# A change to a kernel

A Trainium2 kernel in Tile. Each change is traced through the code before it is run; then its result is given, and at the end why.

## The inputs

From the reference program:

~~~python
D_MODEL = 1024
BATCH = 1
SEQ = 512
DEPTH = 1
N_META = 16
D_RNN = 1280
RNN_BLOCK = 128
N_RNN_BLOCKS = D_RNN // RNN_BLOCK
RNN_CONV = 4
LRU_C = 8.0
RET_HEADS = 4
RET_DK = D_MODEL // RET_HEADS
RET_DV = 2 * RET_DK
RET_CHUNK = 128
ROPE_BASE = 10000.0
D_FF = 3 * D_MODEL
FFN_CONV = 3
EPS = 1e-6
IN_WIDTHS = (D_RNN, D_RNN, RET_HEADS * RET_DK, RET_HEADS * RET_DK,
             RET_HEADS * RET_DV, RET_HEADS * RET_DV, D_MODEL, D_MODEL)
D_IN = sum(IN_WIDTHS)
IN_SPLITS = tuple(sum(IN_WIDTHS[:i + 1]) for i in range(len(IN_WIDTHS) - 1))
kernel_name = 'hybrid_rglru_retention_convffn'
_drawn_inputs = setup_inputs
def setup_inputs(seed: int = 0) -> dict:
    key = jax.random.key(seed)
    ks = jax.random.split(key, 24)
    f32 = jnp.float32
    def nrm(k, shape, scale):
        return jax.random.normal(k, shape, f32) * scale
    u = jax.random.uniform(ks[10], (DEPTH, D_RNN), f32, 0.9, 0.999)
    a_base = u ** (1.0 / LRU_C)
    lru_lambda = jnp.log(a_base) - jnp.log1p(-a_base)
    return {
        'x': nrm(ks[0], (BATCH, SEQ, D_MODEL), 1.0),
        'meta_tokens': nrm(ks[1], (N_META, D_MODEL), 1.0),
        'norm_mix_g': 1.0 + nrm(ks[2], (DEPTH, D_MODEL), 0.01),
        'w_in': nrm(ks[3], (DEPTH, D_MODEL, D_IN), D_MODEL ** -0.5),
        'rnn_conv_w': nrm(ks[4], (DEPTH, RNN_CONV, D_RNN), RNN_CONV ** -0.5),
        'rnn_conv_b': nrm(ks[5], (DEPTH, D_RNN), 0.01),
        'rg_a_w': nrm(ks[6], (DEPTH, N_RNN_BLOCKS, RNN_BLOCK, RNN_BLOCK), RNN_BLOCK ** -0.5),
        'rg_a_b': nrm(ks[7], (DEPTH, D_RNN), 0.01),
        'rg_x_w': nrm(ks[8], (DEPTH, N_RNN_BLOCKS, RNN_BLOCK, RNN_BLOCK), RNN_BLOCK ** -0.5),
        'rg_x_b': nrm(ks[9], (DEPTH, D_RNN), 0.01),
        'lru_lambda': lru_lambda,
        'w_branch_rnn': nrm(ks[11], (DEPTH, D_RNN, D_MODEL), D_RNN ** -0.5),
        'w_branch_ret': nrm(ks[12], (DEPTH, RET_HEADS * RET_DV, D_MODEL), (RET_HEADS * RET_DV) ** -0.5),
        'w_out': nrm(ks[13], (DEPTH, D_MODEL, D_MODEL), D_MODEL ** -0.5),
        'norm_ffn_g': 1.0 + nrm(ks[14], (DEPTH, D_MODEL), 0.01),
        'w_up': nrm(ks[15], (DEPTH, D_MODEL, 2 * D_FF), D_MODEL ** -0.5),
        'ffn_conv_w': nrm(ks[16], (DEPTH, FFN_CONV, 2 * D_FF), FFN_CONV ** -0.5),
        'ffn_conv_b': nrm(ks[17], (DEPTH, 2 * D_FF), 0.01),
        'w_down': nrm(ks[18], (DEPTH, D_FF, D_MODEL), D_FF ** -0.5),
        'norm_final_g': 1.0 + nrm(ks[19], (D_MODEL,), 0.01),
    }
def setup_inputs(seed=0):
    import zlib
    import numpy as np
    out = dict(_drawn_inputs(seed))
    spreads = {}
    factors = {'norm_mix_g': 7.023,
     'rnn_conv_b': 3.202,
     'rg_a_b': 40.959,
     'rg_x_b': 33.898,
     'norm_ffn_g': 34.042,
     'ffn_conv_b': 33.389,
     'norm_final_g': 32.203}
    for name, (base, spread) in spreads.items():
        noise = np.random.default_rng([zlib.crc32(name.encode()), seed]).standard_normal(out[name].shape)
        drawn = base * np.exp(spread * noise) if base else spread * noise
        out[name] = __import__('jax').numpy.asarray(drawn.astype(out[name].dtype))
    for name, factor in factors.items():
        out[name] = (out[name] * factor).astype(out[name].dtype)
    return out
~~~

## The kernel

This version passes the check below. Parts that the changes do not touch are left out, as marked.

~~~python
from contextlib import ExitStack
import concourse.bass as bass
import concourse.tile as tile
from concourse import mybir
from concourse.masks import make_identity
from concourse._compat import with_exitstack
F32 = mybir.dt.float32
F16 = mybir.dt.float16
AF = mybir.ActivationFunctionType
ORDERED = {mybir.EngineType.PE, mybir.EngineType.Activation, mybir.EngineType.DVE}
ALU = mybir.AluOpType
P = 128
T = 528
NM = 16
SEQ = 512
D = 1024
KD = D // P
DR = 1280
NR = DR // P
# ... lines 20 to 23 left out
TQ = T - T0
# ... lines 25 to 37 left out
I0 = [max(T0, j0) for j0, _ in JB]
# ... lines 39 to 43 left out
def hybrid_block_kernel(ctx, tc, x, meta, norm_mix_g, w_in, conv_w, conv_b, rg_a_w, rg_a_b,
# ... lines 45 to 47 left out
    const = ctx.enter_context(tc.tile_pool(name="const", bufs=1))
    xp = ctx.enter_context(tc.tile_pool(name="xp", bufs=4))
    pieces = ctx.enter_context(tc.tile_pool(name="pieces", bufs=46))
    wraw = ctx.enter_context(tc.tile_pool(name="wraw", bufs=2))
    wsp = ctx.enter_context(tc.tile_pool(name="wsp", bufs=10))
    work = ctx.enter_context(tc.tile_pool(name="work", bufs=8))
    small = ctx.enter_context(tc.tile_pool(name="small", bufs=4))
    psum = {}
    def psum_layout(**pools):
        if "scope" in psum:
            psum["scope"].close()
        psum["scope"] = ExitStack()
        for nm, bufs in pools.items():
            psum[nm] = psum["scope"].enter_context(tc.tile_pool(
                name="psum_" + nm, bufs=bufs, space=bass.MemoryType.PSUM, reuse_waits="tile"))
    def acc(name):
        return psum["acc"].tile([P, 2, 512], F32, name=name, tag="acc")
    def bank(name):
        return psum["bank"].tile([P, 512], F32, name=name, tag="bank")
    psum_layout(acc=3, bank=2)
# ... lines 68 to 71 left out
    def wtile(name):
        return work.tile([P, T], F32, name=name, tag="w")
    def split(hi, lo, src, s):
        nc.scalar.activation(hi, src, AF.Copy, scale=s)
        nc.vector.scalar_tensor_tensor(lo, src, s, hi, op0=ALU.mult, op1=ALU.subtract)
    last_load = [None]
    def load(dst, src):
        if last_load[0] is None:
            last_load[0] = nc.sync.dma_start(dst, src)
        else:
            with tc.issue_after(last_load[0].ins):
                last_load[0] = nc.sync.dma_start(dst, src)
    def kmaj(w, k0, nk, c0, ncol):
        return w[k0 * P:(k0 + nk) * P, c0:c0 + ncol].rearrange("(k p) c -> p k c", p=P)
    units = []
    def unit(nk, ncol, parts, fast=False):
        units.append((nk, ncol, parts, fast))
# ... lines 89 to 101 left out
    u_v, u_gr = {}, {}
    def add_v(h):
        u_v[h] = [unit(4, 512, [(0, 0, kmaj(w_in, 4 * a, 4, o_v + 512 * h, 512))]) for a in range(2)]
    def add_gr(h):
        u_gr[h] = [unit(8, 256, [(0, 0, kmaj(w_in, 0, 8, o_gr + 512 * h + 256 * a, 256))], fast=True)
# ... lines 107 to 114 left out
    u_gr[3] = []
    u_ga, u_gb, u_ba, u_bb = [], [], [], []
    def add_ba():
        u_ba.append(unit(10, P, [(0, 0, kmaj(w_brnn, 0, 10, P * len(u_ba), P))]))
    def add_gate(us, o):
        us.append(unit(8, 256, [(0, 0, kmaj(w_in, 0, 8, o + 256 * len(us), 256))], fast=True))
    def add_bb():
        i = len(u_bb) // 2
        for g in range(2):
            rows = w_bret[8 * P * g:8 * P * (g + 1)].rearrange("(i j p) c -> p j i c", i=4, j=2)
            u_bb.append(unit(8, 256, [(4 * j, 0, rows[:, j, :, 256 * i:256 * i + 256]) for j in range(2)], fast=True))
    for i in range(2):
        add_gate(u_ga, o_ga)
        add_ba()
        add_gate(u_gr[3], o_gr + 1536)
        add_ba()
    add_gate(u_ga, o_ga)
    add_ba()
    add_ba()
    for i in range(4):
        add_gate(u_gb, o_gb)
        add_bb()
        if i == 0:
            add_gate(u_ga, o_ga)
        if i < 2:
            add_ba()
    u_out = [unit(2, 1024, [(0, 0, kmaj(w_out, 2 * a, 2, 0, 1024))]) for a in range(4)]
# ... lines 142 to 150 left out
    wviews = []
    loaded = []
    def unit_load(cuts=1):
        nk, ncol, parts, fast = units[len(loaded)]
        raw = wraw.tile([P, 2048], F32, name="raw")
        n = nk * ncol
        rv = raw[:, :n].rearrange("p (k c) -> p k c", k=nk)
        for k0, c0, ap in parts:
            load(rv[:, k0:k0 + ap.shape[1], c0:c0 + ap.shape[2]], ap)
        loaded.append(len(loaded))
        if fast:
            return fast_steps(rv, nk // 2, ncol // 2)
        hk = nk // 2
        hn = hk * ncol
        tiles = []
        def step(i, c):
            def run():
                if c == 0:
# ... lines 169 to 175 stand in the diff
        tiles = []
        top, low = slice(0, bk), slice(bk, 2 * bk)
        left, right = slice(0, bc), slice(bc, 2 * bc)
        def cut(rows, cols):
            def run():
                t = wsp.tile([P, 2, 1024], F16, name="wt")
                src = rv[:, rows, cols]
                n = bk * src.shape[2]
                tv = [t[:, a, :n].rearrange("p (k c) -> p k c", k=bk) for a in range(2)]
                tiles.append(tv)
                split(tv[0], tv[1], src, SW)
            return run
        def sums():
            pair = rv[:, top].rearrange("p k (h c) -> p h k c", h=2)
# ... lines 190 to 220 stand in the diff
    def tick(n=1):
        for _ in range(n):
            if done[0] == len(steps):
                if len(loaded) == len(units):
# ... lines 225 to 231 stand in the diff
    nc.vector.memset(eps_t, EPS)
    grow = wsp.tile([P, D], F32, name="grow", tag="wt")
    nc.scalar.dma_start(grow[0:1], norm_mix_g[None, :])
    sq_t = const.tile([P, 1], F32, name="sq_t")
    nc.scalar.activation(sq_t, eps_t, AF.Sqrt)
    ident = const.tile([P, P], F32, name="ident")
    make_identity(nc, ident)
    ones = const.tile([P, P], F32, name="ones")
    nc.vector.memset(ones, 1.0)
    vt1 = const.tile([P, P], F32, name="vt1")
    vt2 = const.tile([P, 144], F32, name="vt2")
    xh = xslot([P, KD, T + 3], F16, "xh")
    xl = xslot([P, KD, T + 3], F16, "xl")
# ... lines 245 to 247 left out
    same = work.tile([P, T], F32, name="same", tag="w")
    nc.gpsimd.memset(same[:, 0:P], 1.0)
    for base, mult, step in ((0, 1, -8), (7, -1, 8)):
        nc.gpsimd.affine_select(out=same[:, 0:P], in_=same[:, 0:P], compare_op=ALU.is_ge, fill=0.0, base=base,
# ... lines 252 to 254 left out
    nc.gpsimd.affine_select(out=pick[0:8, 0:P], in_=pick[0:8, 0:P], compare_op=ALU.not_equal, fill=1.0, base=0,
# ... lines 256 to 258 left out
    def rms_scale(src, rows, name):
        junk = work.tile([P, D], F16, name="junk", tag="w")
        ss = small.tile([P, 1], F32, name="ss")
        nc.scalar.activation(junk[:rows], src, AF.Square, accum_out=ss[:rows])
# ... lines 263 to 267 left out
    def norm_rows(src, rows, g_bc, xn):
        rs = rms_scale(src, rows, "n")
        for a in range(2):
            nc.vector.scalar_tensor_tensor(xn[a][:rows], src[:, a * 512:(a + 1) * 512], rs[:rows], g_bc[a][:rows],
                                           op0=ALU.mult, op1=ALU.mult)
    def norm_transpose(rows, xhd, xld, s, xn):
        for a in range(2):
            pv = bank("ptr").rearrange("p (b c) -> p b c", c=P)
            for k in range(4):
                nc.tensor.transpose(pv[:, k, :rows], xn[a][:rows, k * P:(k + 1) * P], ident[:rows, :rows])
            sl = slice(4 * a, 4 * a + 4)
# ... lines 279 to 293 left out
    SPLIT = ((0, 0), (0, 1), (1, 0))
# ... lines 295 to 298 left out
    def project(ps, w, col, src, halves, nk):
        for k in range(nk):
            for aw, ax in SPLIT:
                for hf, (c0, n) in enumerate(halves):
                    nc.tensor.matmul(ps[:, hf, :n], w(aw, k, col, P), src(ax, k, c0, n),
                                     start=k == 0 and (aw, ax) == (0, 0), stop=k == nk - 1 and aw == 1)
# ... lines 305 to 308 left out
    def project_half(ps, w, col, src, halves, hf):
        c0, n = halves[hf]
        for k in range(KD):
            for aw, ax in SPLIT:
                nc.tensor.matmul(ps[:, hf, :n], w(aw, k, col, P), src(ax, k, c0, n),
                                 start=k == 0 and (aw, ax) == (0, 0), stop=k == KD - 1 and aw == 1)
    early = {}
    def first_half(n):
        if n > 0:
            early[n] = acc("ps")
        ps = early[n]
        u, col = u_ur[n]
        project_half(ps, wviews[u], col, xf, HR, 0)
# ... lines 322 to 328 left out
    def first_transpose(i, banks):
        xn = xn_t.pop(i)
        c0 = 3 + NM + P * i
# ... lines 332 to 337 left out
        def finish(*half):
            for a in half:
                sl = slice(4 * a, 4 * a + 4)
                split(xh[:, sl, c0:c0 + P], xl[:, sl, c0:c0 + P], pvs[a], S_XN)
        return finish
    warm = work.tile([P, 512], F16, name="warm", tag="w")
    nc.vector.memset(warm, 0.0)
    early[0] = acc("ps")
    def keep_warm(n):
        for _ in range(n):
            nc.tensor.matmul(early[0][:, 0], warm[:, 0:P], warm, start=True, stop=True)
    order = ExitStack()
    order.enter_context(tc.manual_schedule(engines=ORDERED))
    def ptr_banks():
        return [bank("ptr") for _ in range(2)]
    keep_warm(3)
    pg = acc("pg")
# ... lines 355 to 362 left out
    nc.tensor.matmul(pmeta[:, 0:P], pick[0:8, 0:P], gm, start=True, stop=True)
    finish0(0)
    finish0(1)
    pt1 = acc("pt1")
    finish1 = first_transpose(1, [pt1[:, 0], pt1[:, 1]])
    ssm = small.tile([P, 4], F32, name="ssm")
    nc.scalar.activation(xmeta[:, 2 * P:3 * P], xm, AF.Square, accum_out=ssm[:, 0:1])
    nc.tensor.matmul(pmeta[:, 2 * P:2 * P + 1], same[:, 0:P], ssm[:, 0:1], start=True, stop=True)
    nc.scalar.activation(ssm[:, 1:2], pmeta[:, 2 * P:2 * P + 1], AF.Sqrt, scale=1.0 / D, bias=eps_t)
    nc.vector.reciprocal(ssm[:, 2:3], ssm[:, 1:2])
    nc.vector.scalar_tensor_tensor(xm, xm, ssm[:, 2:3], pmeta[:, 0:P], op0=ALU.mult, op1=ALU.mult)
# ... lines 374 to 381 stand in the diff
    first_step()
    finish1(1)
    first_rows(2, rms_scale(token_rows(2), P, "n"))
    first_half(0)
    for i in range(2):
        first_step()
    finish2 = first_transpose(2, ptr_banks())
    finish2(0, 1)
    first_rows(3, rms_scale(token_rows(3), P, "n"))
    first_half(1)
    queue(unit_load(2))
# ... lines 393 to 411 left out
    pt = bank("ptv")
# ... lines 413 to 417 left out
    gfT = const.tile([P, KD], F32, name="gfT")
# ... lines 419 to 428 left out
    def load_gates(nm):
        src = {"a": rg_a_w, "x": rg_x_w}[nm]
        raw = wraw.tile([P, 2048], F32, name="raw")
        load(raw[:, :DR].rearrange("p (n j) -> p n j", n=NR), src.rearrange("n i j -> i n j"))
        gw[nm] = ([piece([P, 2, 512], F16, "gw") for _ in range(3)], raw)
    def split_gates(nm):
        wt, raw = gw[nm]
# ... lines 436 to 438 left out
    def conv_product(n):
        u, col = u_ur[n]
        if n in early:
            ps = early.pop(n)
            project_half(ps, get(u), col, xf, HR, 1)
        else:
            ps = acc("ps")
            project(ps, get(u), col, xf, HR, KD)
        return ps
    def conv_taps(n, ps):
        xv = part(half_x, n)[:, :].rearrange("p (a b) -> p a b", a=2)
        nc.scalar.activation(xv, ps[:, :, 3:267], AF.Identity, scale=cwr[:, 30 + n:31 + n], bias=b_conv[:, n:n + 1])
        for j in (2, 1, 0):
            nc.vector.scalar_tensor_tensor(xv, ps[:, :, j:j + 264], cwr[:, 10 * j + n:10 * j + n + 1], xv,
                                           op0=ALU.mult, op1=ALU.add)
# ... lines 454 to 457 left out
    def rnn_gates(n):
        xs = xr_split.pop(n)
        xr = part(half_x, n)
        gi = wtile("gi")
        for nm, bias, dst in (("a", b_a, part(half_r, n)), ("x", b_x, gi)):
            ps = acc("ps")
            wt = gw[nm][0][n // 4]
            project(ps, lambda a, k, c0, m: wt[:, a, n % 4 * P:n % 4 * P + P], 0, x_of(xs[:, 0], xs[:, 1]),
                    [(0, 264), (264, 264)], 1)
            nc.scalar.activation(dst.rearrange("p (a b) -> p a b", a=2), ps[:, :, :264], AF.Sigmoid,
# ... lines 468 to 471 left out
    def rnn_decay(n):
        r, t = part(half_r, n), part(half_t, n)
        nc.scalar.activation(r, r, AF.Exp, scale=cneg[:, n:n + 1])
        a2 = wtile("a2")
        nc.vector.tensor_mul(a2, r, r)
        nc.vector.scalar_tensor_tensor(t, a2, 1.0, t, op0=ALU.add, op1=ALU.mult)
    def rnn_scan(n):
# ... lines 479 to 481 left out
        nc.vector.tensor_tensor_scan(xr, r, t, 0.0, op0=ALU.mult, op1=ALU.add)
# ... lines 483 to 485 left out
    for n in range(NR):
        ps = conv_product(n)
        if n == 0:
            split_gates("a")
        if n >= LAG:
            tick(2 if n in (6, 8) else 1)
            rnn_gates(n - LAG)
        conv_taps(n, ps)
        if n < 2:
            tick()
        if n == 2:
# ... lines 497 to 499 left out
            psum_layout(acc=4)
# ... lines 501 to 503 left out
    sp = const.tile([P, 8, NR], F32, name="sp")
# ... lines 505 to 516 left out
    nc.vector.scalar_tensor_tensor(sp[:, 7], sp[:, 6], 2.0, sp[:, 0], op0=ALU.mult, op1=ALU.add)
    cneg = const.tile([P, NR], F32, name="cneg")
    cpos = const.tile([P, NR], F32, name="cpos")
    nc.vector.tensor_scalar_mul(cneg, sp[:, 7], -8.0)
    nc.vector.tensor_scalar_mul(cpos, sp[:, 7], 8.0)
    ahead[0] = 6
    SPREAD = ((rnn_tanh, 2, 0), (rnn_decay, 3, 0), (rnn_tanh, 4, 5), (rnn_decay, 5, 5), (rnn_scan, 7, 0), (rnn_scan, 9, 5))
    for n in range(NR):
        ps = acc("ps")
        u, col = u_ug[n // 2], (n % 2) * P
        project(ps, get(u), col, xf, HQ, KD)
        tick()
        nc.scalar.activation(part(gate_g, n)[:, :TQ].rearrange("p (a b) -> p a b", a=2), ps[:, :, :257],
                             AF.Gelu_apprx_tanh, scale=1.0 / (SW * S_XN))
        if n < LAG:
            rnn_gates(NR - LAG + n)
# ... lines 533 to 537 left out
    def branch_a(n):
        g = gate_g.pop(n)[:, :TQ]
        nc.vector.tensor_mul(g, g, half_x.pop(n)[:, T0:])
        oa[n] = piece([P, 2, TQ], F16, "oa")
        split(oa[n][:, 0], oa[n][:, 1], g, S_OA)
    order.close()
# ... lines 544 to 547 left out
    def rotary(u, dst, halves, n, c0, s):
        wv = get(u)
        pp = []
        for m in range(2):
            ps = acc("ps")
            project(ps, wv, m * P, xf, halves, KD)
            tick()
# ... lines 555 to 559 left out
        for m in range(2):
            t1, t2 = wtile("t1"), wtile("t2")
# ... lines 562 to 565 left out
            nc.vector.tensor_tensor(t1[:, :n], t1[:, :n], t2[:, :n], op=ALU.subtract if m == 0 else ALU.add)
# ... lines 567 to 569 left out
    for h in range(HEADS):
        t = [[piece([P, 2, T], F16, f"qk{h}{i}{m}") for m in range(2)] for i in range(2)]
        qk.append(t)
        rotary(u_q[h], t[0], HQ, TQ, T0, S_QK / (SW * S_XN))
# ... lines 574 to 587 left out
    def scores(h):
# ... lines 589 to 594 left out
        def group(pieces):
            ps = acc("ps")
            for bank, b, c0, n in pieces:
                j0 = JB[b][0]
                i = 0
                for m in range(2):
                    for kk, qq in ((0, 0), (0, 1), (1, 0)):
                        kv = k[m][:, kk, j0:j0 + P] if b < 4 else krep[:, m, kk]
                        nc.tensor.matmul(ps[:, bank, :n], kv,
# ... lines 604 to 606 left out
            for bank, b, c0, n in pieces:
                dc = I0[b] - JB[b][0] + c0
                f = wtile("sf")
                nc.vector.scalar_tensor_tensor(f[:, :n], ps[:, bank, :n], S_S / (S_QK * S_QK),
# ... lines 611 to 618 left out
    xlast = const.tile([P, KD, 2, NM], F16, name="xlast")
# ... lines 620 to 623 left out
    def make_forms(g):
# ... lines 625 to 627 left out
        ks = slice(2 * g, 2 * g + 2)
        t = {}
        for i in range(2):
            for j in range(2):
                v = t[i, j] = wtile("xt")[:, :TQ].rearrange("p (k c) -> p k c", k=2)
                k0, (c0, n) = 4 * j + 2 * g, HQ[i]
                nc.vector.tensor_tensor(v, xh[:, k0:k0 + 2, c0:c0 + n], xl[:, k0:k0 + 2, c0:c0 + n], op=ALU.add)
        a11, a12, a21, a22 = t[0, 0], t[0, 1], t[1, 0], t[1, 1]
        nc.vector.tensor_tensor(a22, a22, a21, op=ALU.subtract)
        nc.vector.tensor_tensor(a21, a11, a21, op=ALU.subtract)
        nc.vector.tensor_tensor(a12, a11, a12, op=ALU.subtract)
        nc.vector.tensor_tensor(a12, a12, a22, op=ALU.add)
        nc.vector.scalar_tensor_tensor(a11, a22, -1.0, a11, op0=ALU.mult, op1=ALU.subtract)
        for i, v in enumerate((a12, a22, a11, a21)):
            xs = x_form_t[i // 2]
            split(xs[:, 2 * (i % 2), ks], xs[:, 2 * (i % 2) + 1, ks], v, 1.0)
    def x_forms(nm, a, k):
        if nm[0] == "A":
            c0, n = HQ[int(nm[1]) - 1]
# ... lines 647 to 653 stand in the diff
                for aw, ax in SPLIT:
                    nc.tensor.matmul(ps[:, :257], ws[k // 4](wf, aw, k % 4), src(xf_, ax, k),
                                     start=first and k == 0 and (aw, ax) == (0, 0), stop=k == last_k and aw == 1,
# ... lines 657 to 691 stand in the diff
        vt = []
        wa, wb = get(u_v[h][0]), get(u_v[h][1])
        for b, (j0, nb) in enumerate(JB):
            if b % 2 == 0:
                ps = acc("ps")
            pb = ps[:, b % 2]
            vt.append(piece([P, 2, 512], F16, f"v{h}"))
            i = 0
            if b == 4:
                for r, wr in enumerate((wa, wb)):
                    for a in range(2):
                        for g in range(4):
                            m = 2 * NM if a == 0 else NM
                            xs = xlast[:, 4 * r + g].rearrange("p a t -> p (a t)")
                            nc.tensor.matmul(pb[32 * g:32 * g + m], xs[:, :m], wr(a, g, 0, 512),
                                             start=r == 0 and a == 0, stop=r == 1 and a == 1,
                                             tile_position=(0, 32 * g))
                split(vt[b][:, 0], vt[b][:, 1], pb, S_V / (SW * S_XN))
                continue
            for k in range(KD):
                w = wa if k < 4 else wb
                for ax, aw in SPLIT:
                    nc.tensor.matmul(pb, xf(ax, k, XF + j0, nb), w(aw, k % 4, 0, 512), start=i == 0, stop=i == 23)
                    i += 1
# ... lines 716 to 721 stand in the diff
        ssum = rstd[h] = wtile("ssum")
        for d in range(4):
            ps = acc("ps")
            for hf in range(2):
                lo_i, hi_i = T0 + 257 * hf, T0 + 257 * (hf + 1)
                todo = []
                for b in range(5):
                    s0 = max(I0[b], lo_i)
                    if s0 < hi_i:
                        for va, sa in SPLIT:
                            todo.append((b, s0, va, sa))
# ... lines 733 to 739 left out
            sq = ssum if d == 0 else wtile("sq")
            nc.scalar.activation(sq[:, :TQ].rearrange("p (a b) -> p a b", a=2), pv, AF.Square, scale=un)
            if d > 0:
                nc.vector.tensor_add(ssum[:, :TQ], ssum[:, :TQ], sq[:, :TQ])
            yield
    def head_norm(h):
        ssum = rstd[h]
        ps = acc("ps")
        for hf in range(2):
            nc.tensor.matmul(ps[:, hf, :257], ones, ssum[:, hf * 257:(hf + 1) * 257], start=True, stop=True)
        rt = work.tile([P, T], F32, name="rt", tag="rt", bufs=1)
        nc.scalar.activation(rt[:, :TQ].rearrange("p (a b) -> p a b", a=2), ps[:, :, :257], AF.Sqrt,
                             scale=1.0 / 512.0, bias=eps_t)
        nc.vector.reciprocal(rt[:, :TQ], rt[:, :TQ])
        rstd[h] = rt
    def gate_unit(h, i):
        ot = oraw[h]
        def finish(j, g):
# ... lines 758 to 764 stand in the diff
        nc.vector.tensor_tensor(d[:, :TQ], t0, t1, op=ALU.subtract)
        nc.vector.tensor_tensor(y[:, h0], t0[:, h0], t0[:, h1], op=ALU.subtract)
        nc.vector.tensor_tensor(y[:, h1], d[:, h0], d[:, h1], op=ALU.subtract)
        nc.vector.tensor_tensor(d[:, h0], t0[:, h0], d[:, h1], op=ALU.subtract)
        if i == 0:
            ob_a11.append(piece([P, 2, TQ], F16, "ob11"))
        a11 = ob_a11[h]
        split(a11[:, 0, 257 * i:257 * i + 257], a11[:, 1, 257 * i:257 * i + 257], t0[:, h0], S_OB)
        at = {"A11": (a11, 257 * i)}
        for src, s, nms in ((t1, S_OB, ("A12", "A22")), (y, S_OB, ("F7", "F3")), (d, -S_OB, ("F6", "F5"))):
            t = piece([P, 2, TQ], F16, "ob")
            split(t[:, 0], t[:, 1], src[:, :TQ], s)
            at.update({nm: (t, 257 * n) for n, nm in enumerate(nms)})
        ob.append(at)
    def scale_head(h, i):
        for d in (2 * i, 2 * i + 1):
            nc.vector.tensor_mul(oraw[h][d], oraw[h][d], rstd[h][:, :TQ])
    def gated(h):
# ... lines 783 to 804 stand in the diff
    scores(1)
    scores(2)
    make_forms(1)
# ... lines 808 to 814 stand in the diff
    values(2)
    gated(1)
    values(3)
    gated(2)
    mx, mix_a, sig = {}, [], {}
    HH = [(0, 257), (257, 257)]
    def oa_of(a, k, c0, n):
        return oa[k][:, a, c0:c0 + n]
    def ob_form(nm, a, k):
# ... lines 824 to 834 stand in the diff
        def finish(j, g):
            c = 2 * i + j
            sig.pop(c)
            m = mix_a[c]
            nc.vector.tensor_add(m, m, g[:, :TQ])
# ... lines 840 to 849 stand in the diff
        m = piece([P, TQ], F32, "m")
# ... lines 851 to 867 stand in the diff
        mix_first(2 * i, ps)
# ... lines 869 to 875 stand in the diff
        ps = branch(u_ba, oa_of, NR)
        mix_first(2 * i + 1, ps)
# ... lines 878 to 903 stand in the diff
    h2 = [h2p[i // 2][:, i % 2] for i in range(4)]
    for i in range(4):
        nc.sync.dma_start(h2[i], x2[i * P:(i + 1) * P])
    gffn = pair("gffn")
    halo_x = pair("halo_x")
    for a in range(2):
# ... lines 910 to 916 stand in the diff
            nc.tensor.transpose(ps[:, 1, 2 * c:2 * c + 2], halo_x[c // 4][0:2, c % 4 * P:(c % 4 + 1) * P], ident[0:2, 0:2])
        return ps
# ... lines 919 to 925 stand in the diff
        hs = small.tile([P, 4, KD, 2], F32, name="hs", bufs=1)
        po = ps[:, 0, :4 * KD].rearrange("p (c a t) -> p c a t", a=2, t=2)
        nc.vector.tensor_copy(hs[:, 0], ps[:, 1, :2 * KD].rearrange("p (c t) -> p c t", t=2))
        for a in range(2):
            nc.vector.scalar_tensor_tensor(hs[:, 0], po[:, :, a], 1.0 / (SW * S_MX), hs[:, 0],
                                           op0=ALU.mult, op1=ALU.add)
        nc.vector.tensor_mul(hs[:, 1], hs[:, 0], hs[:, 0])
        return hs
    def halo_finish(hs):
        ps = acc("ps")
        nc.tensor.matmul(ps[:, 0, :2 * KD], ones, hs[:, 1].rearrange("p c t -> p (c t)"), start=True, stop=True)
        ss = small.tile([P, 3, 2], F32, name="hss", bufs=1)
        nc.vector.reduce_sum(ss[:, 0], ps[:, 0, :2 * KD].rearrange("p (c t) -> p t c", t=2),
                             axis=mybir.AxisListType.X)
        nc.scalar.activation(ss[:, 1], ss[:, 0], AF.Sqrt, scale=1.0 / D, bias=eps_t)
        nc.vector.reciprocal(ss[:, 2], ss[:, 1])
        for t in range(2):
# ... lines 943 to 962 stand in the diff
        with tc.high_priority():
            norm_rows(h2[i], P, gffn, xn)
        return xn, halo
# ... lines 966 to 972 stand in the diff
        if i == 1:
            hs = halo_sum(halo)
        out_norm(i - 1, xns[i - 1])
        tick()
        if i == 2:
            halo_finish(hs)
    ahead[0] = 6
    x2f = x_of(x2h, x2l)
    HU = [(0, 258), (256, 258)]
    acts = []
    early = {}
    for ch, (u, col) in enumerate(((u_up[0][0], 0), (u_up[0][0], P), (u_up[0][1], 0))):
        wv = get(u)
        early[ch if ch < 2 else KF] = ps = acc("ps")
        project_half(ps, wv, col, x2f, HU, 0)
    with tc.high_priority():
        out_norm(3, xns[3])
    halves = slice(0, 256), slice(256, 512)
    def act_forms(j, vals):
        (h1, h2_), (t0, t1) = halves, vals
        d, y = gates_t("d"), gates_t("y")
        nc.vector.tensor_tensor(d[:, :SEQ], t0[:, :SEQ], t1[:, :SEQ], op=ALU.subtract)
        nc.vector.tensor_tensor(y[:, h1], t0[:, h1], t0[:, h2_], op=ALU.subtract)
        nc.vector.tensor_tensor(y[:, h2_], d[:, h1], d[:, h2_], op=ALU.subtract)
        nc.vector.tensor_tensor(d[:, h1], t0[:, h1], d[:, h2_], op=ALU.subtract)
# ... lines 998 to 1000 left out
        split(a11[:, 0], a11[:, 1], t0[:, h1], S_ACT)
        at = {"A11": (a11, 0)}
        if j >= 10:
# ... lines 1004 to 1007 left out
            at["A21"] = (a21, 0)
        for src, s, nms in ((t1, S_ACT, ("A12", "A22")), (y, S_ACT, ("F7", "F3")), (d, -S_ACT, ("F6", "F5"))):
            t = piece([P, 2, SEQ], F16, "act")
            split(t[:, 0], t[:, 1], src[:, :SEQ], s)
            at.update({nm: (t, 256 * i) for i, nm in enumerate(nms)})
        acts.append(at)
# ... lines 1014 to 1016 left out
    def up_conv(wv, col, ch):
        if ch in early:
            ps = early.pop(ch)
            project_half(ps, wv, col, x2f, HU, 1)
        else:
            ps = acc("ps")
            project(ps, wv, col, x2f, HU, KD)
# ... lines 1024 to 1026 left out
        for j in (1, 0):
            nc.vector.scalar_tensor_tensor(vv_, ps[:, :, j:j + 256], vt2[:, 48 * j + ch:48 * j + ch + 1], vv_,
                                           op0=ALU.mult, op1=ALU.add)
        return cv
    for j in range(12):
        if j == 9:
            ahead[0] = 8
        wg, wu = get(u_up[j][0]), get(u_up[j][1])
        gates = []
        for m in range(2):
# ... lines 1037 to 1039 left out
            tick()
        vals = []
        for m in range(2):
            f = 2 * j + m
            if f == 1:
                psum_layout(acc=4)
            if f == KF - 1:
                psum_layout(bank=6, acc=1)
# ... lines 1048 to 1050 left out
            tick()
        act_forms(j, vals)
    ahead[0] = 9
    gfin = xslot([P, D], F32, "gfin")
    nc.sync.dma_start(gfin, norm_final_g.partition_broadcast(P))
    PRODUCTS = (("P1", "A11", "B11"), ("P6", "F6", "T2"), ("P7", "F7", "T3"), ("P4", "A22", "T4"),
                ("P5", "F5", "T1"), ("P2", "A12", "B21"), ("P3", "F3", "B22"))
# ... lines 1058 to 1060 left out
    sums = small.tile([P, 4, 4], F32, name="sums", bufs=1)
    def down_product(pd, q, xf_, wf, tt, last):
        w = wviews[u_dn[q]]
        for i in range(2):
            t, c0 = acts[2 * (q % 6) + i][xf_]
            for ax, aw in SPLIT:
                nc.tensor.matmul(pd[:, 256 * tt:256 * tt + 256], t[:, ax, c0 + tt * P:c0 + tt * P + P], w(wf, aw, i),
                                 start=q % 6 == 0 and tt == 0 and i == 0 and (ax, aw) == (0, 0),
                                 stop=q % 6 == last and i == 1 and ax == 1, skip_group_check=True)
    def down_plain(pc, tt):
        w = wviews[u_dn[11]]
        n = 0
        for half in range(2):
            for b in range(2):
                t, c0 = acts[10 + b]["A%d%d" % (tt // 2 + 1, half + 1)]
                for ax, aw in SPLIT:
                    nc.tensor.matmul(pc, t[:, ax, c0 + tt % 2 * P:c0 + tt % 2 * P + P], w(aw, 2 * half + b, 0, 512),
                                     start=n == 0, stop=n == 11)
                    n += 1
    def square(tt, cols, n):
        junk = work.tile([P, 512], F32, name="junk", tag="w")
        nc.scalar.activation(junk[:, :256], h2[tt][:, cols], AF.Square, accum_out=sums[:, tt, n:n + 1])
    def add(i, cols, src, s):
        dst = h2p[i][:, :, cols]
        nc.vector.scalar_tensor_tensor(dst, src.rearrange("p (t c) -> p t c", c=256), s, dst, op0=ALU.mult, op1=ALU.add)
    def total(a, b, name):
        t = work.tile([P, 512], F32, name=name, tag="w")
        nc.vector.tensor_tensor(t, a, b, op=ALU.add)
        return t
    def combine(pd, left, right):
        e1 = work.tile([P, 512], F32, name="e1", tag="w")
        nc.scalar.activation(e1, pd["P1"], AF.Copy)
        yield
        s2 = total(pd["P6"], e1, "s2")
        yield
        s3 = total(pd["P7"], s2, "s3")
        add(1, left, s3, un)
        yield
        add(1, left, pd["P4"], un)
        yield
        s7 = total(pd["P5"], s3, "s7")
        add(1, right, s7, -un)
        s4 = total(pd["P5"], s2, "s4")
        add(0, right, s4, -un)
        yield
        add(0, left, e1, un)
        add(0, left, pd["P2"], un)
        yield
        add(0, right, pd["P3"], -un)
        yield
    def products():
        pd = {nm: bank(nm) for nm, _, _ in PRODUCTS[:6]}
        p3 = acc("P3")
# ... lines 1114 to 1116 left out
    for q in range(6):
        get(u_dn[q])
        run = combine(pd, slice(0, 256), slice(512, 768))
        for nm, xf_, wf in PRODUCTS:
            for tt in range(2):
                down_product(pd[nm], q, xf_, wf, tt, 5)
            tick()
            if q == 5:
                next(run)
    for tt in range(4):
        junk = work.tile([P, 512], F32, name="junk", tag="w")
        nc.scalar.activation(junk.rearrange("p (a b) -> p a b", a=2),
                             h2[tt].rearrange("p (a b) -> p a b", a=2)[:, :, 0:256],
                             AF.Square, accum_out=sums[:, tt, 0:1])
# ... lines 1131 to 1133 left out
    for tt in range(4):
        weigh(tt, 0)
        nc.vector.tensor_scalar(sums[:, tt, 1:2], sums[:, tt, 0:1], inv_d, EPS, op0=ALU.mult, op1=ALU.add)
    pd = products()
    run = combine(pd, slice(256, 512), slice(768, 1024))
    for q in range(6, 11):
        get(u_dn[q])
        for nm, xf_, wf in PRODUCTS:
            for tt in range(2):
                down_product(pd[nm], q, xf_, wf, tt, 4)
            tick()
            if q == 10:
                if nm == "P1":
                    get(u_dn[11])
                next(run)
    nc.scalar.activation(sq_t, sums[:, 3, 1:2], AF.Sqrt)
    for nm, tt in (("spare", 2), ("P1", 3), ("P6", 0), ("P7", 1)):
        down_plain(pd[nm], tt)
        pv = pd[nm].rearrange("p (a b) -> p a b", a=2)
# ... lines 1153 to 1156 left out
        nc.vector.scalar_tensor_tensor(huv, pv, un, hv, op0=ALU.mult, op1=ALU.add)
        junk = work.tile([P, 512], F32, name="junk", tag="w")
        nc.scalar.activation(junk, hu, AF.Square, accum_out=sums[:, tt, 2:3])
        nc.vector.tensor_tensor(hv, huv, gv, op=ALU.mult)
        sd = small.tile([P, 1], F32, name="sd")
        nc.scalar.activation(sd, sums[:, tt, 2:3], AF.Sqrt, scale=inv_d, bias=sums[:, tt, 1:2])
# ... lines 1163 to 1168 left out
    psum["scope"].close()
# ... lines 1170 to 1184 left out
def kernel(**inputs):
# ... lines 1186 to 1190 left out
    def add(name, a):
# ... lines 1192 to 1194 left out
    for name in _INS:
# ... lines 1196 to 1198 left out
        add(f"in_{name}", a)
    rope, dec = _tables()
    add("rope", rope)
    add("decay", dec)
# ... lines 1203 to 1207 left out
~~~

## The check

Each version is built for the chip and then run in the instruction-level simulator with its race detector on. The run must end, and the outputs must be finite and agree with the reference within bounds. A version can fail by a data race, a semaphore race, a deadlock, NaN or inf, wrong values, a read of memory that it has not written, or a refusal by the build. The simulator fills memory that was never written with NaN and refuses most reads of bytes that still belong to an earlier tile. Tile gives a tile its slot at its first write; tiles of one tag take their slots in the order in which the code first writes them, while other ready work may be reordered; a deadlock over slots is found when the kernel is built.

## Change 1, to the kernel above

~~~diff
--- before.py
+++ after.py
@@ -169,7 +169,7 @@
                     tiles.append(wsp.tile([P, 2, 1024], F16, name="wt"))
                 sl = slice(c * hn // cuts, (c + 1) * hn // cuts)
                 split(tiles[i][:, 0, sl], tiles[i][:, 1, sl], raw[:, i * hn:(i + 1) * hn][:, sl], SW)
-            return run
+            return run, c == 0
         wviews.append(lambda a, k, c0, m: tiles[k // hk][:, a, k % hk * ncol + c0:k % hk * ncol + c0 + m])
         return [step(i, c) for i in range(2) for c in range(cuts)]
     def fast_steps(rv, bk, bc):
@@ -190,31 +190,44 @@
             nc.vector.tensor_tensor(pair, pair, rv[:, :, right].rearrange("p (h k) c -> p h k c", h=2), op=ALU.add)
             nc.vector.tensor_tensor(rv[:, low, right], rv[:, top, left], rv[:, low, right], op=ALU.add)
             nc.vector.tensor_tensor(rv[:, low, left], rv[:, low, left], rv[:, low, right], op=ALU.add)
-        at = {"B11": (0, 0), "B21": (1, 0), "B22": (1, bc), "T1": (2, 0), "T3": (2, bc), "T4": (3, 0), "T2": (3, bc)}
+        at = {"B11": (0, 0, 1), "B21": (1, 0, 2), "B22": (1, bc, 2), "T4": (2, 0, 4), "T2": (2, bc, 4),
+              "T1": (3, 0, 5), "T3": (3, bc, 5)}
         def form(nm, a, k):
-            i, c0 = at[nm]
+            i, c0, n = at[nm]
+            while emitted.get(u, 0) < n:
+                emit_step()
             return tiles[i][a][:, k, c0:c0 + bc]
+        u = len(loaded) - 1
         wviews.append(form)
-        return [cut(top, left), cut(low, slice(0, 2 * bc)), sums,
-                cut(top, slice(0, 2 * bc)), cut(low, slice(0, 2 * bc))]
+        return [(cut(top, left), True), (cut(low, slice(0, 2 * bc)), True), (sums, False),
+                (cut(low, slice(0, 2 * bc)), True), (cut(top, slice(0, 2 * bc)), True)]
     steps = []
     done = [0]
     ahead = [6]
     current = [0]
+    emitted, made, freed = {}, {}, {}
+    exact = [False]
     def unit_tiles(u):
         return 4 if units[u][3] else 2
     def emit_step():
-        u, run = steps[done[0]]
+        u, (run, new) = steps[done[0]]
         while len(loaded) < min(u + 2, len(units)):
             queue(unit_load())
         run()
+        emitted[u] = emitted.get(u, 0) + 1
+        made[u] = made.get(u, 0) + new
         done[0] += 1
+    def free(u, n=None):
+        freed[u] = made.get(u, 0) if n is None else freed.get(u, 0) + n
     def queue(new):
         steps.extend((len(loaded) - 1, run) for run in new)
-    def get(u):
+    def start(u):
         current[0] = max(current[0], u)
         while len(loaded) <= u:
             queue(unit_load())
+        return wviews[u]
+    def get(u):
+        start(u)
         while done[0] < len(steps) and steps[done[0]][0] <= u:
             emit_step()
         return wviews[u]
@@ -225,7 +238,10 @@
                     return
                 queue(unit_load())
             u = steps[done[0]][0]
-            if sum(unit_tiles(i) for i in range(current[0], u + 1)) > ahead[0]:
+            if exact[0]:
+                if sum(made.values()) - sum(freed.values()) + steps[done[0]][1][1] > 10:
+                    return
+            elif sum(unit_tiles(i) for i in range(current[0], u + 1)) > ahead[0]:
                 return
             emit_step()
     eps_t = const.tile([P, 1], F32, name="eps_t")
@@ -374,8 +390,7 @@
     nc.tensor.transpose(pmeta[:, P:2 * P], xm, ident)
     keep_warm(3)
     def first_step():
-        steps[done[0]][1]()
-        done[0] += 1
+        emit_step()
     first_step()
     finish1(0)
     split(xh[:, :, 3:3 + NM], xl[:, :, 3:3 + NM], pmeta[:, P:2 * P].rearrange("p (t c) -> p c t", c=8), S_XN)
@@ -647,7 +662,8 @@
             return xf(a, 4 * (int(nm[2]) - 1) + k, c0, n)
         i = ("F3", "F5", "F6", "F7").index(nm)
         return x_form_t[i // 2][:, 2 * (i % 2) + a, k]
-    def fast_products(ws, src, func, finish):
+    def fast_products(us, src, func, finish):
+        ws = [start(u) for u in us]
         last_k = 4 * len(ws) - 1
         def product(ps, wf, xf_, first=False):
             for k in range(last_k + 1):
@@ -657,35 +673,44 @@
                                      skip_group_check=True)
         def keep(dst, ps):
             nc.scalar.activation(dst, ps[:, :257], AF.Copy)
-        kept, last = wtile("kept"), wtile("last")
-        g0, g1 = wtile("g0"), wtile("g1")
+        def release():
+            for u in us:
+                free(u, 1)
         h0, h1 = slice(0, 257), slice(257, TQ)
+        kept = wtile("kept")
         pa = bank("pa")
         product(pa, "B11", "A11", True)
         keep(kept[:, h0], pa)
+        release()
+        yield
+        g0 = wtile("g0")
+        pb = bank("pb")
+        product(pb, "B21", "A12", True)
+        nc.vector.tensor_tensor(g0[:, h0], pb[:, :257], kept[:, h0], op=ALU.add)
+        yield
+        product(pa, "T2", "F6")
+        keep(kept[:, h1], pa)
         yield
         pe = bank("pe")
         product(pe, "T3", "F7", True)
         yield
-        product(pa, "T2", "F6")
-        keep(kept[:, h1], pa)
-        yield
-        pb = bank("pb")
-        product(pb, "B21", "A12", True)
-        nc.vector.tensor_tensor(g0[:, h0], pb[:, :257], kept[:, h0], op=ALU.add)
-        yield
         product(pa, "T1", "F5")
-        keep(last[:, h0], pa)
-        nc.vector.tensor_tensor(g1[:, h1], pe[:, :257], last[:, h0], op=ALU.add)
+        g1 = wtile("g1")
+        keep(g1[:, h0], pa)
+        nc.vector.tensor_tensor(g1[:, h1], pe[:, :257], g1[:, h0], op=ALU.add)
+        release()
         yield
         product(pa, "B22", "F3")
         func(g1[:, h0], pa[:, :257], -1.0, 0)
         func(g1[:, h1], g1[:, h1], -1.0, 257)
         finish(1, g1)
+        release()
+        yield
         product(pe, "T4", "A22")
         nc.vector.tensor_tensor(g0[:, h1], pe[:, :257], kept[:, h1], op=ALU.add)
         func(g0[:, :TQ], g0[:, :TQ], 1.0, 0)
         finish(0, g0)
+        release()
     def gate_func(func):
         return lambda dst, s, sign, c0: nc.scalar.activation(dst, s, func, scale=sign / (SW * S_XN))
     def values(h):
@@ -716,6 +741,8 @@
             split(vt[b][:, 0], vt[b][:, 1], pb, S_V / (SW * S_XN))
             tick()
         vv[h] = vt
+        for u in u_v[h]:
+            free(u)
     def retention_out(h):
         vt, st = vv.pop(h), sc.pop(h)
         ot = oraw[h] = [piece([P, TQ], F32, f"or{h}") for _ in range(4)]
@@ -758,7 +785,7 @@
             nc.vector.tensor_mul(ot[2 * i + j], g[:, :TQ], ot[2 * i + j])
             if j == 0:
                 ob_forms(h, i, ot[2 * i], ot[2 * i + 1])
-        return fast_products([get(u_gr[h][i])], x_forms, gate_func(AF.Silu), finish)
+        return fast_products([u_gr[h][i]], x_forms, gate_func(AF.Silu), finish)
     def ob_forms(h, i, t0, t1):
         h0, h1 = slice(0, 257), slice(257, TQ)
         d, y = wtile("d"), wtile("y")
@@ -783,22 +810,25 @@
         other = retention_out(h + 1)
         for i in range(2):
             a = gate_unit(h, i)
-            next(a)
+            advance(a, 1)
             if i == 0:
                 head_norm(h)
-            for _ in range(2):
-                next(a)
-                tick()
+            advance(a, 2)
             next(other)
             scale_head(h, i)
-            for _ in range(2):
-                next(a)
-                tick()
+            advance(a, 2)
             next(other)
-            for _ in a:
-                pass
+            advance(a, 1)
+            rest(a)
         for _ in other:
             pass
+    def advance(run, n, each=1):
+        for _ in range(n):
+            next(run)
+            tick(each)
+    def rest(run):
+        for _ in run:
+            tick()
     scores(0)
     values(0)
     make_forms(0)
@@ -808,7 +838,10 @@
     values(1)
     scores(3)
     psum_layout(acc=2, bank=4)
-    ahead[0] = 9
+    for u in range(u_v[1][1] + 1):
+        free(u)
+    exact[0] = True
+    order.enter_context(tc.manual_schedule(engines=ORDERED))
     for _ in retention_out(0):
         pass
     gated(0)
@@ -824,11 +857,8 @@
         t, c0 = ob[k][nm]
         return t[:, a, c0:c0 + 257]
     def mix_unit(us, i):
-        return fast_products([get(us[i])], x_forms, gate_func(AF.Sigmoid), lambda j, g: sig.update({2 * i + j: g[:, :TQ]}))
+        return fast_products([us[i]], x_forms, gate_func(AF.Sigmoid), lambda j, g: sig.update({2 * i + j: g[:, :TQ]}))
     def mix_products(i):
-        ua, ub = u_bb[2 * i], u_bb[2 * i + 1]
-        ws = [get(ua), get(ub)]
-        current[0] = ua
         def func(dst, src, sign, c0):
             s = sig[2 * i + (sign < 0)][:, c0:c0 + dst.shape[1]]
             nc.vector.scalar_tensor_tensor(dst, src, sign / (SW * S_OB), s, op0=ALU.mult, op1=ALU.mult)
@@ -840,10 +870,12 @@
             mt = piece([P, 2, TQ], F16, "mx")
             split(mt[:, 0], mt[:, 1], m, S_MX)
             mx[c] = mt
-        return fast_products(ws, ob_form, func, finish)
+        return fast_products(u_bb[2 * i:2 * i + 2], ob_form, func, finish)
     def branch(us, src, nk):
         ps = acc("pm")
-        project(ps, get(us.pop(0)), 0, src, HH, nk)
+        u = us.pop(0)
+        project(ps, get(u), 0, src, HH, nk)
+        free(u)
         tick(2)
         return ps[:, :, :257]
     def mix_first(c, ps):
@@ -851,17 +883,25 @@
         nc.vector.scalar_tensor_tensor(m.rearrange("p (a b) -> p a b", a=2), ps, 1.0 / (SW * S_OA),
                                        sig.pop(c).rearrange("p (a b) -> p a b", a=2), op0=ALU.mult, op1=ALU.mult)
         mix_a.append(m)
-    def advance(run, n):
-        for _ in range(n):
-            next(run)
-            tick()
-    def rest(run):
-        for _ in run:
-            pass
+    def out_products(i, ks, ps=None, halo=None):
+        first = ps is None
+        if first:
+            ps = acc("ps")
+        c0 = 2 + P * i
+        for n in range(2):
+            for k in ks:
+                w = get(u_out[k // 2])
+                for a, aw in SPLIT:
+                    nc.tensor.matmul(ps[:, n], mx[k][:, a, c0:c0 + P], w(aw, k % 2, n * 512, 512),
+                                     start=first and k == 0 and (a, aw) == (0, 0),
+                                     stop=k == ks[-1] and k > 5 and a == 1)
+                if halo is not None:
+                    halo_part(halo, 4 * n + k // 2, 4 * (k % 2))
+        return ps
     def gate_a(i, run=None):
         if run is None:
             run = mix_unit(u_ga, i)
-            next(run)
+            advance(run, 1)
         advance(run, 4)
         ps = branch(u_ba, oa_of, NR)
         rest(run)
@@ -869,7 +909,7 @@
     gate_a(0)
     for i in range(2):
         run = gate_unit(3, i)
-        next(run)
+        advance(run, 1)
         if i == 0:
             head_norm(3)
         advance(run, 2)
@@ -878,26 +918,29 @@
         scale_head(3, i)
         advance(run, 2)
         after = mix_unit(u_ga, i + 1)
-        next(after)
+        advance(after, 1)
         rest(run)
         gate_a(i + 1, after)
     mix_first(5, branch(u_ba, oa_of, NR))
-    def gate_b(i):
-        ahead[0] = 10
-        run = mix_unit(u_gb, i)
-        advance(run, 3)
-        ahead[0] = 12
-        advance(run, 2)
+    def gate_b(i, run, fill):
+        if run is None:
+            run = mix_unit(u_gb, i)
+            advance(run, 1)
+        advance(run, 4)
+        product = mix_products(i)
+        advance(product, 1, 2)
         rest(run)
-        for _ in mix_products(i):
-            tick(2)
-        tick()
-    gate_b(0)
-    gate_a(3)
-    gate_b(1)
-    mix_first(7, branch(u_ba, oa_of, NR))
-    gate_b(2)
-    gate_b(3)
+        advance(product, 4, 2)
+        after = fill()
+        rest(product)
+        return after
+    def first_of(us, i):
+        run = mix_unit(us, i)
+        advance(run, 1)
+        return run
+    gate_a(3, gate_b(0, None, lambda: first_of(u_ga, 3)))
+    mix_first(7, gate_b(1, None, lambda: branch(u_ba, oa_of, NR)))
+    first_out = gate_b(3, gate_b(2, None, lambda: first_of(u_gb, 3)), lambda: out_products(0, range(4)))
     x2h = xslot([P, KD, TQ], F16, "x2h")
     x2l = xslot([P, KD, TQ], F16, "x2l")
     h2p = [xslot([P, 2, D], F32, f"h2{i}") for i in range(2)]
@@ -910,7 +953,6 @@
         sl = slice(a * 512, (a + 1) * 512)
         nc.sync.dma_start(gffn[a], norm_ffn_g[sl].partition_broadcast(P))
         nc.sync.dma_start(halo_x[a][0:2], meta[NM - 2:NM, sl])
-    wo = [get(u) for u in u_out]
     def halo_start():
         ps = acc("ps")
         for c in range(KD):
@@ -919,7 +961,7 @@
     def halo_part(ps, c, k0):
         pv = ps[:, 0, 4 * c:4 * c + 4]
         for k in range(k0, k0 + 4):
-            w = wo[k // 2]
+            w = get(u_out[k // 2])
             nc.tensor.matmul(pv, w(0, k % 2, c * P, P), mx[k][:, :, 0:2], start=k == 0, stop=False)
             nc.tensor.matmul(pv[:, 0:2], w(1, k % 2, c * P, P), mx[k][:, 0, 0:2], start=False, stop=k == KD - 1)
     def halo_sum(ps):
@@ -943,20 +985,9 @@
             nc.vector.scalar_tensor_tensor(hs[:, 2, :, t], hs[:, 0, :, t], ss[:, 2, t:t + 1], gfT,
                                            op0=ALU.mult, op1=ALU.mult)
         split(x2h[:, :, 0:2], x2l[:, :, 0:2], hs[:, 2], S_X2)
-    psum_layout(bank=2, acc=3)
-    def out_proj(i):
-        ps = acc("ps")
+    def out_proj(i, ps=None):
         halo = halo_start() if i == 1 else None
-        c0 = 2 + P * i
-        for n in range(2):
-            j = 0
-            for k in range(KD):
-                for a, aw in SPLIT:
-                    nc.tensor.matmul(ps[:, n], mx[k][:, a, c0:c0 + P], wo[k // 2](aw, k % 2, n * 512, 512),
-                                     start=j == 0, stop=j == 23)
-                    j += 1
-                if halo is not None:
-                    halo_part(halo, 4 * n + k // 2, 4 * (k % 2))
+        ps = out_products(i, (4, 5, 7, 6), ps) if ps is not None else out_products(i, range(KD), None, halo)
         hv = h2[i].rearrange("p (a b) -> p a b", a=2)
         nc.vector.scalar_tensor_tensor(hv, ps, 1.0 / (SW * S_MX), hv, op0=ALU.mult, op1=ALU.add)
         xn = pair("xo")
@@ -966,7 +997,10 @@
     def out_norm(i, xn):
         c0 = 2 + P * i
         norm_transpose(P, x2h[:, :, c0:c0 + P], x2l[:, :, c0:c0 + P], S_X2, xn)
-    xns = [out_proj(0)[0]]
+    xns = [out_proj(0, first_out)[0]]
+    order.close()
+    exact[0] = False
+    psum_layout(bank=2, acc=3)
     for i in range(1, 4):
         xn, halo = out_proj(i)
         xns.append(xn)
~~~

### Trace

1. Hunks in order.
- `step` returns `(run, c == 0)`; `fast_steps` swaps the last two cuts, and `form` emits its own steps on demand (tag `wt`, 10 slots).
- `emit_step` unpacks pairs and counts `made` and `emitted`; `free`, `start` and `exact` are new (`wraw`, 2 slots).
- `tick` gets a second limit of 10 tiles.
- `first_step` now calls `emit_step()`.
- `fast_products` takes unit numbers, reorders the products, drops `last`, and releases by count (banks `pa`, `pb`, `pe`).
- `values`, `branch`, `gated`, `mix_unit` and `mix_products` are adapted.
- `order` is re-entered after the layout `acc=2, bank=4`.
- `gate_b` interleaves a fill; `out_products` splits output row 0 into two parts; the layout `bank=2, acc=3` moves later.

2. Do the swapped cuts still match their names? After `sums`, the old code cut top as T1|T3 into tile 2 and low as T4|T2 into tile 3. The new code cuts low first, so tile 2 holds T4|T2 and tile 3 holds T1|T3. The `at` table says T4 (2,0), T2 (2,bc), T1 (3,0), T3 (3,bc). The thresholds 1, 2, 4, 5 count `sums` as step 3. B11 and B21 are cut before `sums` overwrites `rv`. The match is complete.

3. Are the products still right? `pa` takes B11 with start, then T2, T1 and B22. `pe` takes T3 with start, then T4. `pb` takes B21. `kept[h0]` = P1, `kept[h1]` = P1+P6, `g0[h0]` = P2+P1, and `g1[h1]` = P7+P1+P6+P5. `g1[h0]` serves as scratch and is read by the add before `func(g1[:, h0], ...)` rewrites it. Each bank has one open group, so one group's start clears no other's bits, which is what the Trainium skill's PSUM page warns of.

4. Do four banks suffice under a fixed order? In `gate_b`, the run holds `pa`, `pb` (already read) and `pe`; the product's first step takes a fourth. `rest(run)` frees three. The product then takes two more and the fill one, which makes at most 4. This closes.

5. Do ten `wt` slots suffice in the second manual region? At the product's first step, gb has 2 live tiles after its T1, and B11 of both bb units forces bb0's four and bb1's first: 2+5 = 7. Before T1 both bb units hold 3 each plus their last cuts, at most 8. After T1, 4 are live; the last fill adds out0 and out1, giving 8. Ticks stop at 10. The `release` calls (tile 0 after B11, tile 3 after T1, tile 1 after B22, tile 2 after T4) follow the true last uses.

6. Is `start` loading raws too early? It runs at the first `next`. By then all five steps of the preceding unit have been emitted, so raw slots are free for bb0 and bb1.

7. Are `sig` and `mx` present when used? `func` in `mix_products` reads `sig[2i+1]` only at B22, after `rest(run)`. sig[7] comes from `gate_a(3)` and survives `gate_b(1)`, which writes keys 2 and 3. `out_products(0, range(4))` runs in `gate_b(3)`, after mx 0 to 3. The rest uses (4,5,7,6): start is false there, and stop falls at k=6. The order is sound.

8. Now `first_step`. The old body was `steps[done[0]][1]()` and a count; it loaded nothing. The new body reaches `while len(loaded) < min(u + 2, len(units)): queue(unit_load())`. Which units are loaded then? Two calls precede `first_half(0)`, whose `project_half` reads k = 0..7 through `tiles[k // hk]`, so both tiles of unit 0 exist after two steps. Hence unit 0 has two steps, and calls 3 and 4, in `for i in range(2)`, belong to unit 1. It was queued in lines left out.

9. Call 3 has u = 1, so the loop wants three units loaded. With two loaded, it now loads unit 2 with `cuts=1`. Then the explicit `queue(unit_load(2))`, which used to load unit 2, loads unit 3. The raws of units 0 and 1 are both finished after call 4, so units 2 and 3 fill both `wraw` slots. Formerly only unit 2 did.

10. What takes the next raw? `load_gates` does `raw = wraw.tile(...)` for gate "a". It is defined after these lines, and its tile must exist before `split_gates("a")` at n = 0. So the raw order is unit 2, unit 3, gate a. Gate a's DMA must wait until every split of unit 2 has read its raw. Formerly unit 2 and gate a fitted in the two slots together.

11. Where are unit 2's splits? At n = 0, `conv_product(0)` finds `early` and calls `get(u_ur[0])`, an early unit, so nothing new is emitted. `split_gates("a")` follows. The first visible `tick()` comes after `conv_taps(0)`, later in the code. The region is inside `tc.manual_schedule(engines=ORDERED)`, with Activation and DVE fixed. So gate a's split waits for the DMA, the DMA for unit 2's raw, and that for splits queued behind gate a's split on the same engines. This is a cycle.

12. Could lines 393 to 411 break it? If they called `first_step` four times for the old four-step unit 2, the new sequence spends two on unit 2 and two on unit 3 (four steps), and the first unit 3 step also loads unit 4. Gate a then waits for half-split unit 3: the same cycle. Only other emission counts there would escape. Those lines are left out, so this stays open.

13. Other accesses. The second `order.enter_context` reuses a closed stack. `psum_layout(bank=2, acc=3)` comes after `out_proj(0)` has read `first_out`. The rest keeps values and waits sound. The riskiest alteration is the extra raw load through `first_step`. No race or wrong value is visible, so the forecast is a slot deadlock around `wraw` found at build, with a pass possible only if hidden steps drain the extra unit.

Verdict before the run: it deadlocks (chance of passing: 40 in 100).

### Result

The version deadlocked.

~~~text
DeadlockException: Deadlock detected!
Tile raw_372 (needed by I-373, InstDMACopy from kernel.py::83) is waiting for a slot of tag 'raw' (without tag= or offset=, a tile's tag is its name) of pool 'wraw' (bufs=2); all of that tag's slots are held by raw_297, raw_319.
If the tiles on a line above must be live at the same time, raise bufs= for their tag or give some of them another tag.
  line 1238, in kernel: with tile.TileContext(nc) as tc:
~~~

## Trying a fix

Steps 9 to 11 found this fault: `raw_372`, likely gate a's raw, waits for a `wraw` slot, while `raw_297` and `raw_319`, likely units 2 and 3, hold both. `first_step` must run its step without `emit_step`'s early load; no other printed call changed so.

~~~diff
--- before.py
+++ after.py
@@ -391,5 +391,6 @@
     keep_warm(3)
     def first_step():
-        emit_step()
+        steps[done[0]][1][0]()
+        done[0] += 1
     first_step()
     finish1(0)
~~~

The early raws are again loaded as in the passing version, so unit 2 and gate a share the two `wraw` slots. Steps run here stay out of `made` and `emitted`; that is harmless, since `free` equates freed with made for these units and `get` goes by `done`. The main risk is a later deadlock in the second manual region, over `wt`, `w` or the banks, which the early one may have hidden. Chance of passing: 69 in 100.

The patched version passed the check.

The pass confirms that the extra load in `first_step` set off the deadlock, and that no second fault in the later regions stops the check; the patched version was not run on a chip. It does not confirm which units held the slots: the try's names, its sentence on unit 2 and gate a included, rest on left-out lines. If tiles and instructions are numbered in one count, as `raw_372` with `I-373` suggests, the message speaks against units 2 and 3 as the holders. Between the two loads of step 9, `first_half(1)` alone writes 24 matmuls, while `raw_297` and `raw_319` lie only 22 apart. The patch cures the fault for the check. It gives up the early load and the `made` and `emitted` counts for these steps.

## Why change 1 failed

The deciding rule comes from the code and the message: a slot of `wraw` passes on when the readers of its raw are done, and under `tc.manual_schedule(engines=ORDERED)` those splits keep their written places on Activation and DVE. A load may therefore not wait for splits that stand behind its own reader. Before the change, `first_step` ran its step without loading, so the written `queue(unit_load(2))` came next.

On a chip. The build stops while the instructions are being ordered, so no program exists and nothing reaches a chip.

The trace in hindsight. Steps 8 to 11 decided it, and the message and the patched version bear out their mechanism, an early load that leaves a later raw without a slot. Part of the bookkeeping is inference from left-out lines: step 8's count of unit 0's steps, step 9's "With two loaded", step 10's choice of gate "a" as the next raw, and step 11's claim that unit 2's splits are the ones that come too late. The case in step 12, with a half-split unit 3 and unit 4 in the slots, stays possible. The result settles the doubt that step 12 left open: the hidden lines do not drain the extra unit. The patched version keeps the reordered cuts, the release counts, the `sig` order and the split output row, and none of them stopped the check. Step 5 counts the last cuts twice: each `bb` unit cuts four tiles and releases tile 0 after B11, so before T1 at most three are live, the last cut among them. The two units hold at most 6 then, not 8; the bound of ten slots is not touched.

To carry over. When a helper that only ran a prepared step is replaced by one that also loads ahead, count the tiles that now stand before each later load against the slots of their pool. Then find, in the fixed engine order, the readers that must free them, and see that none stands behind a reader of the load that waits.
